# A change to a kernel

A Trainium2 kernel in raw Bass. Each change is traced through the code before it is run; then its result is given, and at the end why.

## The inputs

From the reference program:

~~~python
D_MODEL = 1024
BATCH = 1
SEQ = 1024
DEPTH = 1
DEC_BATCH = 1
DEC_SEQ = 32
PAST_LEN = 2048
CHUNK = 64
D_MIX = D_MODEL
D_MLSTM = D_MIX // 2
N_MLSTM_HEADS = 4
DH = D_MLSTM // N_MLSTM_HEADS
D_POOL = D_MIX - D_MLSTM
POOL_WINDOWS = (2, 4, 8, 16)
N_POOL_GROUPS = len(POOL_WINDOWS)
D_POOL_GROUP = D_POOL // N_POOL_GROUPS
POOL_STATE = max(POOL_WINDOWS) - 1
D_IN = 4 * D_MLSTM + 2 * N_MLSTM_HEADS + D_POOL
N_EXPERT_GROUPS = 4
EXPERTS_PER_GROUP = 4
N_EXPERTS = N_EXPERT_GROUPS * EXPERTS_PER_GROUP
TOP_K_INNER = 2
D_EXPERT = 512
EPS = 1e-6
M_INIT = -1e30
kernel_name = "hymba_mlstm_multipool_hiermoe_stream_step"
_drawn_inputs = setup_inputs
def setup_inputs(seed: int = 0) -> dict:
    key = jax.random.key(seed)
    ks = jax.random.split(key, 24)
    f32 = jnp.float32
    H = N_MLSTM_HEADS
    def nrm(k, shape, scale):
        return jax.random.normal(k, shape, f32) * scale
    b_gates = jnp.concatenate([nrm(ks[8], (DEPTH, H), 0.1),
                               jnp.linspace(3.0, 6.0, H, dtype=f32)[None, :] + nrm(ks[9], (DEPTH, H), 0.1)], axis=-1)
    return {
        'x_prompt': nrm(ks[0], (BATCH, SEQ, D_MODEL), 1.0),
        'x_sample': nrm(ks[1], (DEC_BATCH, DEC_SEQ, D_MODEL), 1.0),
        'state_mlstm_C': nrm(ks[2], (DEPTH, DEC_BATCH, H, DH, DH), 0.05),
        'state_mlstm_n': nrm(ks[3], (DEPTH, DEC_BATCH, H, DH), 0.05),
        'state_mlstm_m': nrm(ks[4], (DEPTH, DEC_BATCH, H), 1.0),
        'cache_pool': nrm(ks[5], (DEPTH, DEC_BATCH, POOL_STATE, D_POOL), 1.0),
        'norm1_g': 1.0 + nrm(ks[6], (DEPTH, D_MODEL), 0.02),
        'w_in': nrm(ks[7], (DEPTH, D_MODEL, D_IN), D_MODEL ** -0.5),
        'b_gates': b_gates,
        'mh_norm_g': 1.0 + nrm(ks[10], (DEPTH, D_MLSTM), 0.02),
        'pool_w': nrm(ks[11], (DEPTH, N_POOL_GROUPS, D_POOL_GROUP, D_POOL_GROUP), D_POOL_GROUP ** -0.5),
        'pool_scale': 1.0 + nrm(ks[12], (DEPTH, D_POOL), 0.1),
        'w_out': nrm(ks[13], (DEPTH, D_MIX, D_MODEL), D_MIX ** -0.5),
        'norm2_g': 1.0 + nrm(ks[14], (DEPTH, D_MODEL), 0.02),
        'w_router_group': nrm(ks[15], (DEPTH, D_MODEL, N_EXPERT_GROUPS), D_MODEL ** -0.5),
        'b_router_group': nrm(ks[16], (DEPTH, N_EXPERT_GROUPS), 0.01),
        'w_router_expert': nrm(ks[17], (DEPTH, D_MODEL, N_EXPERTS), D_MODEL ** -0.5),
        'b_router_expert': nrm(ks[18], (DEPTH, N_EXPERTS), 0.01),
        'w_gate': nrm(ks[19], (DEPTH, N_EXPERTS, D_MODEL, D_EXPERT), D_MODEL ** -0.5),
        'w_up': nrm(ks[20], (DEPTH, N_EXPERTS, D_MODEL, D_EXPERT), D_MODEL ** -0.5),
        'w_down': nrm(ks[21], (DEPTH, N_EXPERTS, D_EXPERT, D_MODEL), D_EXPERT ** -0.5),
        'norm_f_g': 1.0 + nrm(ks[22], (D_MODEL,), 0.02),
    }
def setup_inputs(seed=0):
    import zlib
    import numpy as np
    out = dict(_drawn_inputs(seed))
    spreads = {}
    factors = {'mh_norm_g': 3.517,
     'b_router_group': 5.02,
     'b_router_expert': 25.015,
     'norm_f_g': 8.017,
     'norm2_g': 3.296}
    for name, (base, spread) in spreads.items():
        noise = np.random.default_rng([zlib.crc32(name.encode()), seed]).standard_normal(out[name].shape)
        drawn = base * np.exp(spread * noise) if base else spread * noise
        out[name] = jnp.asarray(drawn.astype(out[name].dtype))
    for name, factor in factors.items():
        out[name] = (out[name] * factor).astype(out[name].dtype)
    return out
~~~

## The kernel

This version passes the check below. Parts that the changes do not touch are left out, as marked.

~~~python
import concourse.bass as bass
from concourse import mybir
from contextlib import ExitStack
def hymba_step(nc, x_prompt, x_sample, state_C, state_n, state_m, cache_pool, norm1_g, w_in, b_gates,
               mh_norm_g, pool_w, pool_scale, w_out, norm2_g, w_rg, b_rg, w_re, b_re,
               w_gate, w_up, w_down, norm_f_g,
               y_prompt, y_sample, C_prompt, n_prompt, m_prompt, pool_prompt,
               C_sample, n_sample, m_sample, pool_sample):
    F32, I32, U32 = mybir.dt.float32, mybir.dt.int32, mybir.dt.uint32
    ALU, ACT, AX = mybir.AluOpType, mybir.ActivationFunctionType, mybir.AxisListType
    P = 128
    D = x_prompt.shape[2]
    SEQ, DEC = x_prompt.shape[1], x_sample.shape[1]
    H, DH = state_C.shape[2], state_C.shape[3]
    DM = H * DH
    NG, GW = pool_w.shape[1], pool_w.shape[2]
    HIST = cache_pool.shape[2]
    DIN = w_in.shape[2]
    NE, FE = w_gate.shape[1], w_gate.shape[3]
# ... lines 20 to 23 left out
    KD = D // P
    KF = FE // P
    NT = SEQ // P + 1
    LAST = NT - 1
    DECP = 1
    TILE = [0, NT - 1] + list(range(1, NT - 1))
    ROWS = [DEC if t == DECP else P for t in range(NT)]
    START = [TILE[t] * P for t in range(NT)]
# ... lines 32 to 34 left out
    Q0, K0, V0, O0, G0, U0 = 0, DM, 2 * DM, 3 * DM, 4 * DM, 4 * DM + 2 * H
    NP, RP, NQ = 5, 30, 4
    BLOCK = NP * RP
    PIECE = D // NQ
    MAXB = -(-TOK // BLOCK)
    CAP = MAXB * BLOCK
    NB = NE + (2 * TOK - NE) // BLOCK
# ... lines 42 to 45 left out
    KH, FH = KD // 2, KF // 2
    ids_d = nc.dram_tensor("ids_d", [TABLE, 1], I32).ap()
    h2_d = nc.dram_tensor("h2_d", [TOK, D], F32).ap()
    x1_d = nc.dram_tensor("x1_d", [TOK, D], F32).ap()
    YROWS = -(-NB * BLOCK // P) * P
    ye_d = nc.dram_tensor("ye_d", [YROWS, D], F32).ap()
    ctx = ExitStack()
    with ctx:
        def sb(name, shape, dt=F32):
            return ctx.enter_context(nc.sbuf_tensor(name, shape, dt))
        def sem(name):
            return ctx.enter_context(nc.semaphore(name))
        win = sb("win", [P, KD * DIN])
        win_v = win[:, :].rearrange("p (k n) -> p k n", k=KD)
        wg = win[:, 0:KD * FE].rearrange("p (k f) -> p k f", k=KD)
        wu = win[:, KD * FE:2 * KD * FE].rearrange("p (k f) -> p k f", k=KD)
        wd = win[:, 2 * KD * FE:2 * KD * FE + KF * D].rearrange("p (k d) -> p k d", k=KF)
        wout = sb("wout", [P, KD, D])
        xbuf = sb("xbuf", [P, 4, D])
        xn = sb("xn", [P, D])
        hT = sb("hT", [P, KD, PAIR])
        xn2 = sb("xn2", [P, D])
        h2T = sb("h2T", [P, KD, P])
# ... lines 69 to 71 left out
        sig = sb("sig", [P, 2, DM])
# ... lines 73 to 80 left out
        mixT = sb("mixT", [P, KD, P])
        Cp = sb("Cp", [P, H, V1])
        Cs = sb("Cs", [P, H, V1])
        wr = sb("wr", [P, KD, NR])
# ... lines 85 to 97 left out
        g1 = sb("g1", [P, KD])
        g2 = sb("g2", [P, KD])
        g2m = sb("g2m", [P, KD])
        qcol = sb("qcol", [P, 1], I32)
        psc = sb("psc", [P, NG])
        bgt = sb("bgt", [P, 2 * H])
        brt = sb("brt", [P, NR])
        mhg = sb("mhg", [P, DM])
# ... lines 106 to 109 left out
        sm = sb("sm", [P, 96])
# ... lines 111 to 130 left out
        gates = sb("gates", [P, 2, NT])
# ... lines 132 to 134 left out
        picks = sig[:, 0, 0:NT * NE].rearrange("p (t e) -> p t e", t=NT)
        tabi = sb("tabi", [1, 2 * (NB + 1) + 1], I32)
        off = 2 * KD * FE + KF * D
        xg = wout[:, 0:2, :].rearrange("p a b -> p (a b)")[:, 0:NP * PIECE].rearrange("p (a d) -> p a d", a=NP)
        xgT = wout[:, 2:4, :].rearrange("p a b -> p (a b)")[:, 0:KD * NP * 32].rearrange(
            "p (k a i) -> p k a i", k=KD, a=NP)
        yrow = wout[:, 4:6, :].rearrange("p a b -> p (a b)")[:, 0:NP * PIECE].rearrange("p (a d) -> p a d", a=NP)
        hid = win[:, off:off + KF * BLOCK].rearrange("p (k n) -> p k n", k=KF)
        off += KF * BLOCK
        sgl = win[:, off:off + 2 * BLOCK].rearrange("p (k n) -> p k n", k=2)
        off += 2 * BLOCK
# ... lines 146 to 148 left out
        RING = 4
        ya = [win[:, (2 * i) * D:(2 * i + 1) * D] for i in range(RING)]
        yb = [win[:, (2 * i + 1) * D:(2 * i + 2) * D] for i in range(RING)]
        nfg = win[:, 14 * D:15 * D]
        yo = [win[:, (15 + i) * D:(16 + i) * D] for i in range(2)]
        scrap = win[:, 17 * D:18 * D]
        xa = [xn[:, :], xn2[:, :]] + [m[:, :, :].rearrange("p k t -> p (k t)")[:, 0:D] for m in (hT, h2T, mixT)]
        xa += [xbuf[:, t % 4, :] for t in range(NT - 4, NT)]
        B = [ctx.enter_context(nc.psum_tensor(f"bank{i}", [P, 512], F32)) for i in range(8)]
        def bank(i, rows, a, b):
            return B[i][0:rows, 0:a * b].rearrange("p (a b) -> p a b", a=a)
        x_in = [sem(f"x_in{i}") for i in range(4)]
# ... lines 161 to 167 stand in the diff
                 "state_ready", "hv_ready", "hs0", "hm_ready", "hmt2_done", "mixa_ready", "u_done",
                 "u_ready", "dlt_ready", "pm_done", "mixb_ready", "out0_done", "out_done", "x1_ready", "rs20",
                 "xn2_ready", "x1_stored", "h2_stored", "h2T_done", "h2T_ready", "lo_done",
                 "lo_read", "rexp_in", "rexp", "route_ready", "rank_done", "rank_read", "slot_ready",
                 "scat0", "scat1", "hist_done", "hist_ready", "ul_ready", "ulT_done", "ul_out",
                 "stores", "table_ready"]
        S = {n: sem(n) for n in names}
        gathered = sem("gathered")
        yrows = [[sem(f"yrows{n}{b}") for b in range(RING)] for n in range(2)]
# ... lines 177 to 183 left out
        mixed, fs0, yo_ready, back = sem("mixed"), sem("fs0"), sem("yo_ready"), sem("back")
        def hT_of(t, k):
            return hT[:, k, P:PAIR] if t == DECP else hT[:, k, 0:P]
# ... lines 187 to 192 left out
        def pair_of(which, t, n):
            b3, b1 = PAIRED[which]
            c0, c1 = (P, PAIR) if t == DECP else (0, P)
            return (B[b3][:, 0:3 * PAIR].rearrange("p (a b) -> p a b", a=3)[:, :, c0:c1] if n == 0
                    else B[b1][:, 0:PAIR].rearrange("p (a b) -> p a b", a=1)[:, :, c0:c1])
        def turn_a(t):
            return 2 + t % 2
        def turn_b(t):
# ... lines 201 to 206 stand in the diff
        SMALL, LATE = 6, 8
        @block.sync
        def _(sp):
            def load_x(t):
                src = x_prompt[0, START[t]:START[t] + P, :] if t != DECP else x_sample[0, :, :]
                sp.dma_start(xbuf[0:ROWS[t], t % 4, :], src).then_inc(x_in[t % 4], 16)
            load_x(0)
# ... lines 214 to 221 stand in the diff
            small(mhg[:, :], mh_norm_g[0:1, :].broadcast_to([P, DM]))
            small(cach, cache_pool[0, 0])
            small(m0s[:, :], state_m[0, 0:1, :].rearrange("a h -> h a"))
            small(Cs[:, :, 0:DH], state_C[0, 0].rearrange("h d v -> d h v"))
            small(Cs[:, :, DH:V1], state_n[0, 0:1].rearrange("a h d -> d h a"))
            load_x(2)
            def late(dst, src):
                sp.dma_start(dst, src, allow_slow_non_contiguous=True).then_inc(S["late_in"], 16)
# ... lines 230 to 241 left out
            def load_gate_up(e, half):
                for n, (dst, src) in enumerate(((wg, w_gate), (wu, w_up))):
                    sp.dma_start(dst[:, half * KH:(half + 1) * KH, :],
                                 src[0, bass.ds(e, 1), :, :].rearrange(
                                     "a (p k) f -> p (a k) f", p=P)[:, half * KH:(half + 1) * KH, :]
                                 ).then_inc(w_loaded[2 * half + n], 16)
            def load_down(e, half):
                sp.dma_start(wd[:, half * FH:(half + 1) * FH, :],
# ... lines 250 to 253 left out
            for t in range(NT):
                R = ROWS[t]
                if t < FILL:
                    yz = ye_d[t * YROWS // FILL:(t + 1) * YROWS // FILL, :].rearrange("r (a b) -> (r a) b", b=P)
                    n = YROWS // FILL * (D // P) // P
# ... lines 259 to 283 left out
            sp.dma_start(nfg, norm_f_g.rearrange("(a d) -> a d", a=1).broadcast_to([P, D])).then_inc(back, 16)
# ... lines 285 to 289 left out
            for t in range(NT - 4):
                sp.dma_start(xa[t][0:ROWS[t], :], x1_d[START[t]:START[t] + ROWS[t], :]).then_inc(back, 16)
# ... lines 292 to 312 left out
        def _(pool):
            step = [0]
            def link(ins):
                step[0] += 1
                ins.then_inc(S["pool_step"], 1)
                pool.wait_ge(S["pool_step"], step[0])
# ... lines 319 to 336 left out
            for q in range(NQ):
                link(g.memset(qcol[32 * q:32 * q + 32, :], q))
            link(g.iota(ioi[:, :], pattern=[[1, 64]], base=0, channel_multiplier=0))
            g.iota(tokid[:, :], pattern=[[NQ * P, NT]], base=0, channel_multiplier=NQ).then_inc(S["consts"], 1)
            def carry_wait():
                g.tensor_tensor(pad[:, 1:2], pad[:, 0:1], pad[:, 0:1], ALU.mult).then_inc(carried, 1)
            def pool_mean(t):
# ... lines 344 to 354 left out
                link(g.tensor_tensor(sA[:, :, 0:R + 14], cur[:, :, 0:R + 14], cur[:, :, 1:R + 15], ALU.add))
                link(g.tensor_tensor(sB[:, 1:, 0:R + 12], sA[:, 1:, 0:R + 12], sA[:, 1:, 2:R + 14], ALU.add))
                link(g.tensor_tensor(sA[:, 2:, 0:R + 8], sB[:, 2:, 0:R + 8], sB[:, 2:, 4:R + 12], ALU.add))
                link(g.tensor_tensor(sB[:, 3:, 0:R], sA[:, 3:, 0:R], sA[:, 3:, 8:R + 8], ALU.add))
# ... lines 359 to 391 left out
            h2_q = h2_d.rearrange("t (q d) -> (t q) d", q=NQ)
# ... lines 393 to 397 left out
            def load_ids(row):
                src = ids_d[bass.ds(row, 32 * NP), :].rearrange("(i a) o -> i (a o)", a=NP)
                pool.dma_start(idraw, src.unsqueeze(0).broadcast_to([NQ, 32, NP])).then_inc(ids_in, 16)
            def add_quarter():
                g.tensor_tensor(idt, idraw, qcol[:, :].broadcast_to([P, NP]), ALU.add).then_inc(carried, 1)
# ... lines 403 to 420 left out
            pool.wait_ge(y_stored, 16 * NQ * nblocks + 16 * NQ)
# ... lines 422 to 425 left out
            for t in range(NT):
                R = ROWS[t]
                if t >= RING:
                    pool.wait_ge(mixed, 2 * (t - RING + 1))
                for n, dst in enumerate((ya, yb)):
                    g.indirect_dma_start(out=dst[t % RING][0:R, :], out_offset=None, in_=ye_d,
                                         in_offset=bass.IndirectOffsetOnAxis(
                                             ap=yslot[0:R, n, t:t + 1].bitcast(U32), axis=0)
                                         ).then_inc(yrows[n][t % RING], 16)
        @block.scalar
        def _(act):
            step = [0]
            def link(ins):
                step[0] += 1
                ins.then_inc(S["act_step"], 1)
                act.wait_ge(S["act_step"], step[0])
            a = nc.scalar
            def rsqrt_start(src, rows, c, n, scale, done):
                link(a.activation(sm[0:rows, c:c + n], src, ACT.Ln, bias=epst[0:rows, :], scale=scale))
                a.activation(sm[0:rows, c + n:c + 2 * n], sm[0:rows, c:c + n], ACT.Exp, scale=-0.5).then_inc(S[done], 1)
            def norm_in(t):
                R = ROWS[t]
                act.wait_ge(x_in[t % 4], 16 * (t // 4 + 1))
                after(act, "xn_ready", t)
                after(act, "xT_done", t)
                link(a.activation(xn[0:R, :], xbuf[0:R, t % 4, :], ACT.Square, accum_out=sm[0:R, 0:1]))
                rsqrt_start(sm[0:R, 0:1], R, 1, 1, 1.0 / D, "rs0")
            def v_o(t):
                R, b = ROWS[t], t % 2
                after(act, "v_done", t + 1)
                a.activation(vaug[0:R, b, :, 0:DH], bank(turn_a(t), R, H, DH), ACT.Copy).then_inc(S["v_ready"], 1)
# ... lines 457 to 463 stand in the diff
                after(act, "hmt_ready", t + 1)
                after(act, "num_done", t)
                for h in range(H):
                    last = a.activation(dexp[0:R, h, 0:R], bank(4, R, H, R)[:, h], ACT.Exp, bias=hmt[0:R, h:h + 1])
                last.then_inc(S["d_ready"], 1)
            def route_exps(t):
                R = ROWS[t]
                after(act, "rexp_in", t + 1)
                a.activation(rt[0:R, 24:28], rt[0:R, 20:24], ACT.Exp, accum_out=rt[0:R, 28:29])
                a.activation(rt[0:R, 30:31], rt[0:R, 29:30], ACT.Exp).then_inc(S["rexp"], 1)
            def q_k_pair():
                for which, (dst, name, scale) in enumerate(((qT, "q", 1.0), (kT, "k", DH ** -0.5))):
                    after(act, name + "_done", 2)
                    for t in (0, DECP):
                        R, b = ROWS[t], t % 2
                        a.activation(dst[:, b, 0:3, 0:R], pair_of(which, t, 0), ACT.Copy, scale=scale)
                        a.activation(dst[:, b, 3:4, 0:R], pair_of(which, t, 1), ACT.Copy, scale=scale
# ... lines 481 to 487 left out
            def q_k(t):
                R, b = ROWS[t], t % 2
                after(act, "q_done", t + 1)
                a.activation(qT[:, b, :, 0:R], bank(turn_a(t), P, H, R), ACT.Copy).then_inc(S["q_ready"], 1)
                after(act, "k_done", t + 1)
                a.activation(kT[:, b, :, 0:R], bank(turn_b(t), P, H, R), ACT.Copy, scale=DH ** -0.5).then_inc(S["k_ready"], 1)
            def gates_u(t):
                R, b = ROWS[t], t % 2
                after(act, "gz_ready", t + 1)
                a.activation(sm[0:R, 60:64], sm[0:R, 56:60], ACT.Exp, scale=-1.0).then_inc(S["gexp"], 1)
                after(act, "gu1", t + 1)
                a.activation(sm[0:R, 68:72], sm[0:R, 64:68], ACT.Ln).then_inc(S["gln"], 1)
# ... lines 500 to 506 left out
            def head_norm(t):
                R = ROWS[t]
                after(act, "hv_ready", t + 1)
                for h in range(H):
                    link(a.activation(nsb[0:R, h, 0:DH], isb[0:R, h, 0:DH], ACT.Square, accum_out=sm[0:R, 16 + h:17 + h]))
                rsqrt_start(sm[0:R, 16:20], R, 20, H, 1.0 / DH, "hs0")
            def head_exps(t):
# ... lines 514 to 516 left out
                a.activation(HM[32:32 + H, 0:R], A4[:, 0:R], ACT.Exp, bias=mprev)
                a.activation(HM[64:64 + H, 0:R], mrun[:, t % 2, 0:R], ACT.Exp, scale=-1.0)
                a.activation(HM[96:96 + H, 0:R], HM[0:H, 0:R], ACT.Exp, bias=A4[:, R - 1:R])
                a.activation(dec1[:, :], A4[:, R - 1:R], ACT.Exp, bias=mprev).then_inc(S["hexp"], 1)
            def mix_a(t):
                R = ROWS[t]
                after(act, "hmt2_done", t + 1)
                a.activation(mixT[:, 0:H, 0:R], bank(4, P, H, R), ACT.Copy).then_inc(S["mixa_ready"], 1)
            def norm_2(t):
# ... lines 526 to 530 left out
                link(a.activation(xn2[0:R, :], xbuf[0:R, t % 4, :], ACT.Square, accum_out=sm[0:R, 8:9]))
                rsqrt_start(sm[0:R, 8:9], R, 9, 1, 1.0 / D, "rs20")
# ... lines 533 to 569 left out
            for signal, credit in ((silu_ready, 4), (y_stored, 16 * NQ)):
                act.sem_inc(signal, credit)
            with act.Fori(1, nblocks + 1) as j:
                for f in range(KF):
                    act.wait_ge(gu_done, 4 * j + (f + 1))
                    act.wait_ge(hid_ready, 4 * j + max(f - 1, 0))
                    a.activation(sgl[:, f % 2, :], B[GB[f]][:, 0:BLOCK], ACT.Silu).then_inc(silu_ready, 1)
                act.wait_ge(y_ready, 3 * j + 3)
                rows = ye_d[bass.ds(j * BLOCK - BLOCK, BLOCK), :].rearrange("(i a) d -> i a d", a=NP)
                for q in range(NQ):
                    act.dma_start(rows[:, :, q * PIECE:(q + 1) * PIECE], yrow[32 * q:32 * q + RP, :, :]).then_inc(y_stored, 16)
            act.wait_ge(y_stored, 16 * NQ * nblocks + 16 * NQ)
            for t in range(NT):
                R = ROWS[t]
                act.wait_ge(mixed, 2 * (t + 1))
# ... lines 585 to 587 left out
                link(a.activation(scrap[0:R, :], xa[t][0:R, :], ACT.Square, accum_out=sm[0:R, c:c + 1]))
                link(a.activation(sm[0:R, c + 1:c + 2], sm[0:R, c:c + 1], ACT.Ln, bias=epst[0:R, :], scale=1.0 / D))
                a.activation(sm[0:R, c + 2:c + 3], sm[0:R, c + 1:c + 2], ACT.Exp, scale=-0.5).then_inc(fs0, 1)
        @block.vector
        def _(dve):
            step = [0]
            def link(ins):
                step[0] += 1
                ins.then_inc(S["dve_step"], 1)
                dve.wait_ge(S["dve_step"], step[0])
# ... lines 598 to 600 left out
            def newton(rows, ss, y0, c, n, scale):
                t1, t2 = sm[0:rows, c:c + n], sm[0:rows, c + n:c + 2 * n]
                link(v.tensor_scalar(t1, ss, scale, EPS, ALU.mult, ALU.add))
                link(v.tensor_tensor(t2, y0, y0, ALU.mult))
                link(v.tensor_tensor(t2, t2, t1, ALU.mult))
                link(v.tensor_scalar(t2, t2, -0.5, 1.5, ALU.mult, ALU.add))
                link(v.tensor_tensor(t1, t2, y0, ALU.mult))
                return t1
            def norm_x(t):
                R = ROWS[t]
                after(dve, "rs0", t + 1)
                r = newton(R, sm[0:R, 0:1], sm[0:R, 2:3], 3, 1, 1.0 / D)
                after(dve, "xT_done", t)
                v.tensor_scalar(xn[0:R, :], xbuf[0:R, t % 4, :], r, None, ALU.mult).then_inc(S["xn_ready"], 1)
            def h_evac(t):
# ... lines 616 to 620 left out
                for n in range(2):
                    last = v.tensor_tensor(hT[:, 4 * n:4 * n + 4, c:c + R], bank(n, P, 4, R),
                                           wide(g1[:, 4 * n:4 * n + 4], [P, 4, R]), ALU.mult)
                last.then_inc(S["hT_ready"], 1)
            def h2_evac(t):
# ... lines 626 to 628 left out
                for n in range(2):
                    last = v.tensor_tensor(h2T[:, 4 * n:4 * n + 4, 0:R], bank(h2_bank(t, n), P, 4, R),
                                           wide(g2[:, 4 * n:4 * n + 4], [P, 4, R]), ALU.mult)
                last.then_inc(S["h2T_ready"], 1)
            def sigmoid_o(t):
                R, b = ROWS[t], t % 2
                after(dve, "eo_ready", t + 1)
                link(v.tensor_scalar(sig[0:R, b, :], sig[0:R, b, :], 1.0, None, ALU.add))
                link(v.reciprocal(sig[0:R, b, :], sig[0:R, b, :]))
                link(v.tensor_tensor(sig[0:R, b, :], sig[0:R, b, :], mhg[0:R, :], ALU.mult))
            def mix_start(t):
# ... lines 640 to 642 left out
                v.tensor_copy(hmt[0:R, :], B[7][0:R, 0:P]).then_inc(S["hmt_ready"], 1)
                after(dve, "dec_done", t + 1)
                v.tensor_copy(dcy[:, :], B[0][:, 0:H]).then_inc(S["dcy_ready"], 1)
                after(dve, "kt_done", t + 1)
                dve.wait_ge(S["hmt_ready"], t + 1)
# ... lines 648 to 652 left out
            def logits(t):
                R = ROWS[t]
                after(dve, "lo_done", t + 1)
                v.tensor_tensor(rt[0:R, 0:NR], B[7][0:R, 0:NR], brt[0:R, :], ALU.add).then_inc(S["lo_read"], 1)
                dve.wait_ge(S["lo_read"], t + 1)
            def first_max(R, src, mx, onehot, tmp):
                link(v.tensor_reduce(out=mx, in_=src, axis=AX.X, op=ALU.max))
                link(v.tensor_tensor(tmp, src, mx.broadcast_to([R, 4]), ALU.is_equal))
                link(v.scalar_tensor_tensor(out=tmp, in0=tmp, scalar=-8.0, in1=iof[0:R, 0:4], op0=ALU.mult, op1=ALU.add))
                link(v.tensor_reduce(out=rt[0:R, 159:160], in_=tmp, axis=AX.X, op=ALU.min))
                link(v.tensor_tensor(onehot, tmp, rt[0:R, 159:160].broadcast_to([R, 4]), ALU.is_equal))
            def routing(t):
# ... lines 665 to 669 left out
                mg, m1, m2 = rt[0:R, 56:57], rt[0:R, 57:58], rt[0:R, 58:59]
# ... lines 671 to 676 left out
                link(v.tensor_reduce(out=les, in_=cube.rearrange("p (e g) -> p e g", e=EPG), axis=AX.X, op=ALU.add))
                first_max(R, les, m1, oh1, tmp)
                link(v.scalar_tensor_tensor(out=les2, in0=oh1, scalar=M_INIT, in1=les, op0=ALU.mult, op1=ALU.add))
                first_max(R, les2, m2, oh2, tmp)
                v.tensor_tensor(rt[0:R, 29:30], m2, m1, ALU.subtract).then_inc(S["rexp_in"], 1)
# ... lines 682 to 684 left out
                v.tensor_tensor(oh[0:R, t, 2, :], oh[0:R, t, 0, :], oh[0:R, t, 1, :], ALU.add).then_inc(S["route_ready"], 1)
                after(dve, "rexp", t + 1)
                link(v.scalar_tensor_tensor(out=rt[0:R, 60:61], in0=rt[0:R, 30:31], scalar=1.0, in1=rt[0:R, 28:29],
                                            op0=ALU.add, op1=ALU.mult))
                link(v.reciprocal(gates[0:R, 0, t:t + 1], rt[0:R, 60:61]))
                link(v.tensor_tensor(gates[0:R, 1, t:t + 1], gates[0:R, 0, t:t + 1], rt[0:R, 30:31], ALU.mult))
            def places(t):
# ... lines 692 to 694 left out
                link(v.tensor_tensor(place, B[7][0:R, 0:NE], cnt[0:R, :], ALU.add))
                link(v.tensor_tensor(place, place, ecap[0:R, :], ALU.add))
                v.tensor_tensor(cnt[:, :], B[7][:, NE:2 * NE], cnt[:, :], ALU.add).then_inc(S["rank_read"], 1)
                for n in range(2):
                    link(v.tensor_tensor(rt[0:R, 96 + 16 * n:112 + 16 * n], oh[0:R, t, n, :], place, ALU.mult))
                    link(v.tensor_reduce(out=slotf[0:R, n, t:t + 1], in_=rt[0:R, 96 + 16 * n:112 + 16 * n], axis=AX.X, op=ALU.add))
                v.tensor_copy(slots[0:R, :, t:t + 1], slotf[0:R, :, t:t + 1]).then_inc(S["slot_ready"], 1)
            def numerators(t):
# ... lines 703 to 706 left out
                h3 = B[6][0:R, 0:3 * V1].rearrange("p (a b) -> p a b", a=3)
                link(v.tensor_tensor(isb[0:R, 0:3, :], bank(4, R, 3, V1), wide(inter[:, 0:3], [R, 3, V1]), ALU.mult))
                link(v.tensor_tensor(isb[0:R, 3:4, :], h3[:, 0:1], wide(inter[:, 3:4], [R, 1, V1]), ALU.mult))
                v.tensor_tensor(nsb[0:R, 0:3, :], bank(5, R, 3, V1), isb[0:R, 0:3, :], ALU.add)
                v.tensor_tensor(nsb[0:R, 3:4, :], h3[:, 1:2], isb[0:R, 3:4, :], ALU.add).then_inc(S["nsb_ready"], 1)
                st = Cs if t == DECP else Cp
                for h in range(H):
                    src = B[6][:, 2 * V1:3 * V1] if h == 3 else bank(1, P, 3, V1)[:, h]
                    last = v.scalar_tensor_tensor(out=st[:, h, :], in0=st[:, h, :], scalar=dcy[:, h:h + 1], in1=src,
                                                  op0=ALU.mult, op1=ALU.add)
                last.then_inc(S["state_ready"], 1)
            def gate_logs(t):
                R = ROWS[t]
# ... lines 720 to 727 stand in the diff
                after(dve, "gexp", t + 1)
                v.tensor_scalar(u, e, 1.0, None, ALU.add).then_inc(S["gu1"], 1)
                dve.wait_ge(S["gu1"], t + 1)
                link(v.scalar_tensor_tensor(out=nd, in0=u, scalar=1.0, in1=e, op0=ALU.subtract, op1=ALU.subtract))
                link(v.reciprocal(ru, u))
                link(v.tensor_tensor(nd, nd, ru, ALU.mult))
                after(dve, "gln", t + 1)
# ... lines 735 to 740 stand in the diff
                dve.wait_ge(S["nsb_ready"], t + 1)
                raw = nsb[0:R, :, DH:V1]
                link(v.scalar_tensor_tensor(out=den.unsqueeze(2), in0=raw, scalar=-1.0, in1=raw, op0=ALU.mult, op1=ALU.max))
                link(v.tensor_tensor(den, den, hmt[0:R, 64:64 + H], ALU.max))
                link(v.reciprocal(den, den))
                v.tensor_tensor(isb[0:R, :, 0:DH], nsb[0:R, :, 0:DH], wide(den, [R, H, DH]), ALU.mult).then_inc(S["hv_ready"], 1)
                after(dve, "hs0", t + 1)
                r = newton(R, sm[0:R, 16:20], sm[0:R, 24:28], 28, H, 1.0 / DH)
                link(v.tensor_tensor(isb[0:R, :, 0:DH], isb[0:R, :, 0:DH], wide(r, [R, H, DH]), ALU.mult))
                v.tensor_tensor(isb[0:R, :, 0:DH], isb[0:R, :, 0:DH], sig[0:R, b, :].rearrange("p (h d) -> p h d", h=H),
                                ALU.mult).then_inc(S["hm_ready"], 1)
            def scans(t):
# ... lines 753 to 755 left out
                v.tensor_copy(gt[:, :, 0:R], B[7][0:H, 0:2 * P].rearrange("p (a b) -> p a b", a=2)[:, :, 0:R]
# ... lines 757 to 759 left out
                link(v.tensor_tensor_scan(bcs[:, 0:R], ones[0:H, 0:R], lf, 0.0, ALU.mult, ALU.add))
                link(v.tensor_tensor_scan(mrun[:, b, 0:R], lf, gi, mprev, ALU.add, ALU.max))
# ... lines 762 to 775 left out
            def residual(t):
                R = ROWS[t]
                for n, (name, b) in enumerate((("out0_done", turn_a(t)), ("out_done", turn_b(t)))):
                    after(dve, name, t + 1)
                    v.tensor_tensor(xbuf[0:R, t % 4, 512 * n:512 * n + 512], B[b][0:R, :],
                                    xbuf[0:R, t % 4, 512 * n:512 * n + 512], ALU.add).then_inc(S["x1_ready"], 1)
            def norm_x1(t):
                R = ROWS[t]
                after(dve, "rs20", t + 1)
                r = newton(R, sm[0:R, 8:9], sm[0:R, 10:11], 11, 1, 1.0 / D)
# ... lines 786 to 801 left out
            for i in range(NT + 2):
# ... lines 803 to 811 left out
                    places(LAST - 1)
                    norm_x1(LAST)
                    continue
                if i + 1 < NT:
                    norm_x(i + 1)
                if i + 1 == DECP:
                    h_evac(DECP)
                if i == 1:
# ... lines 820 to 825 stand in the diff
                    mix_start(i - 1)
# ... lines 827 to 834 stand in the diff
                    mix_b(i - 1)
                    numerators(i - 1)
                if i == 0:
                    after(dve, "hist_done", 1)
                    v.tensor_copy(hist_s[:, :, :], bank(3, P, NG, HIST)).then_inc(S["hist_ready"], 1)
                if i < NT:
                    gate_logs(i)
                if 1 <= i <= NT:
# ... lines 843 to 851 left out
            for n in range(2):
                last = v.tensor_copy(uout[:, n, :], B[4 + n][0:HIST, :])
            last.then_inc(S["ul_out"], 1)
            NJ = NB + 1
            dve.wait_ge(S["rank_read"], NT)
            nb, ci, bs = (tabs[:, c * NE:(c + 1) * NE] for c in range(3))
            big = tabs[:, 3 * NE:3 * NE + NE * MAXB].rearrange("p (e k) -> p e k", e=NE)
            link(v.tensor_scalar(rt[:, 0:MAXB], iof[:, 0:MAXB], float(BLOCK), None, ALU.mult))
            link(v.tensor_tensor(big, wide(cnt[:, :], [P, NE, MAXB]), rt[:, 0:MAXB].unsqueeze(1).broadcast_to([P, NE, MAXB]), ALU.is_gt))
            link(v.tensor_reduce(out=nb, in_=big, axis=AX.X, op=ALU.add))
            link(v.tensor_scalar(nb[:, 0:1], nb[:, 0:1], 1.0, None, ALU.max))
            link(v.tensor_tensor_scan(ci, ones[:, 0:NE], nb, 0.0, ALU.mult, ALU.add))
            link(v.tensor_tensor(bs, ci, nb, ALU.subtract))
            link(v.scalar_tensor_tensor(out=rowof[:, :], in0=bs, scalar=float(BLOCK), in1=ecap[:, :], op0=ALU.mult, op1=ALU.subtract))
# ... lines 866 to 869 left out
            link(v.tensor_reduce(out=ej, in_=tab[:, :, :], axis=AX.X, op=ALU.add))
# ... lines 871 to 873 left out
            link(v.tensor_reduce(out=bj, in_=tab[:, :, :], axis=AX.X, op=ALU.add))
            link(v.tensor_tensor(rj, jj, bj, ALU.subtract))
            link(v.tensor_scalar(rj, rj, float(BLOCK), None, ALU.mult))
            link(v.scalar_tensor_tensor(out=rj, in0=ej, scalar=float(CAP), in1=rj, op0=ALU.mult, op1=ALU.add))
# ... lines 878 to 882 left out
            def gather_turn(j):
                dve.wait_ge(gathered, 16 * NP * j)
                v.transpose(xgT.rearrange("p k a i -> p a k i"), xg.rearrange("p a (i k) -> p a k i", k=KD)).then_inc(xt_raw, 1)
                dve.wait_ge(xt_raw, j)
                flat = xgT.rearrange("p k a i -> p k (a i)")
                v.tensor_tensor(flat, flat, wide(g2m[:, :], [P, KD, NP * 32]), ALU.mult).then_inc(gx_ready, 1)
            def y_window(b, n):
                at = B[b][:, 0:n * BLOCK]
                return bass.AP(at.tensor, at.offset, [list(at.ap[0]), [BLOCK, n], [RP, NP], [1, 32]])
# ... lines 892 to 895 left out
            for n in range(2):
                link(v.tensor_tensor(picks, oh[:, :, n, :], rowof[:, :].unsqueeze(1).broadcast_to([P, NT, NE]), ALU.mult))
                link(v.tensor_reduce(out=rt[:, NT * n:NT * n + NT], in_=picks, axis=AX.X, op=ALU.add))
            link(v.tensor_tensor(slotf[:, :, :], slotf[:, :, :], rt[:, 0:2 * NT].rearrange("p (a t) -> p a t", a=2), ALU.add))
            v.tensor_copy(yslot[:, :, :], slotf[:, :, :]).then_inc(S["yslot_ready"], 1)
            with dve.Fori(1, nblocks + 1) as j:
                for f in range(KF):
                    dve.wait_ge(silu_ready, 4 * j + (f + 1))
                    v.tensor_tensor(hid[:, f, :], B[GB[f]][:, BLOCK:2 * BLOCK], sgl[:, f % 2, :],
                                    ALU.mult).then_inc(hid_ready, 1)
                dve.wait_ge(gu_done, 4 * j + 4)
                gather_turn(j + 1)
# ... lines 908 to 925 stand in the diff
                dve.wait_ge(fs0, t + 1)
                r = newton(R, sm[0:R, c:c + 1], sm[0:R, c + 2:c + 3], c + 3, 1, 1.0 / D)
                if t >= 2:
                    dve.wait_ge(y_out[b], 16 * (t // 2))
                v.scalar_tensor_tensor(out=yo[b][0:R, :], in0=xa[t][0:R, :], scalar=r, in1=nfg[0:R, :],
                                       op0=ALU.mult, op1=ALU.mult).then_inc(yo_ready, 1)
            dve.wait_ge(back, 16 * (NT - 3))
            for t in range(NT + 1):
# ... lines 934 to 938 left out
        def _(pe):
            def mm(out, lhsT, rhs, first=True, last=True):
                return nc.tensor.matmul(out, lhsT, rhs, start=first, stop=last)
            def transposed(b, src, rows, name, n=4, sems=S):
                for k in range(n):
                    ins = nc.tensor.transpose(bank(b, P, n, rows)[:, k], src[:, k * P:(k + 1) * P], ident[0:rows, 0:rows])
# ... lines 945 to 959 left out
                if t == LAST - 1:
                    after(pe, "x1_ready", 2 * t + 2)
                else:
                    after(pe, "mixb_ready", t + 1)
                    after(pe, "state_ready", t + 1)
                transposed(h2_bank(t, 0), xn2[0:R, 0:512], R, None)
                transposed(h2_bank(t, 1), xn2[0:R, 512:1024], R, "h2T_done")
            def rows_by(b, t, c, w, name):
                R = ROWS[t]
# ... lines 969 to 974 stand in the diff
                    for k in range(KD):
                        last = mm(bank(b, P, 4, R)[:, n], win_v[:, k, c + n * P:c + (n + 1) * P], hT[:, k, 0:R],
                                  k == 0, k == KD - 1)
                last.then_inc(S[name], 1)
            def cols_by_pair(which, c, name):
                for n in range(4):
                    out = B[PAIRED[which][0]][:, n * PAIR:(n + 1) * PAIR] if n < 3 else B[PAIRED[which][1]][:, 0:PAIR]
                    for k in range(KD):
                        last = mm(out, win_v[:, k, c + n * P:c + (n + 1) * P], hT[:, k, :], k == 0, k == KD - 1)
                last.then_inc(S[name], 2)
            def mix_start(t):
                R, b = ROWS[t], t % 2
                if t == 0:
                    after(pe, "q_ready", 2)
                    after(pe, "k_ready", 2)
                    after(pe, "u_ready", 2)
                after(pe, "hexp", t + 1)
                after(pe, "lo_read", t - 1 if t == LAST else t)
                if t == LAST:
# ... lines 994 to 999 stand in the diff
                after(pe, "dec4_ready", t + 1)
                after(pe, "h2T_ready", t - 1 if t == LAST else t)
                after(pe, "hT_ready", min(t + 2, NT))
                after(pe, "mixb_ready", t)
                mm(B[0][:, 0:H], ones[0:H, :], dec4[:, :]).then_inc(S["dec_done"], 1)
                after(pe, "hist_ready", 1)
                after(pe, "k_ready", t + 1)
                after(pe, "nsb_ready", t)
                for h in range(H):
                    last = mm(bank(5, R, H, R)[:, h], kT[:, b, h, 0:R], qT[:, b, h, 0:R])
# ... lines 1010 to 1014 left out
            def mix_sums(t):
                R, b = ROWS[t], t % 2
                st = Cs if t == DECP else Cp
                h3 = B[6][:, 0:3 * V1].rearrange("p (a b) -> p a b", a=3)
                after(pe, "kw_ready", t + 1)
                after(pe, "d_ready", t + 1)
                for h in range(H):
                    mm(h3[0:R, 0] if h == 3 else bank(4, R, 3, V1)[:, h], qT[:, b, h, 0:R], st[:, h, :])
                after(pe, "pt_ready", t + 1)
                for h in range(H):
                    last = mm(h3[0:R, 1] if h == 3 else bank(5, R, 3, V1)[:, h], dexp[0:R, h, 0:R], vaug[0:R, b, h, :])
                last.then_inc(S["num_done"], 1)
                after(pe, "h2T_ready", t - 1 if t == LAST else t)
                for h in range(H):
# ... lines 1029 to 1037 stand in the diff
                    return
                after(pe, "q_ready", t + 1)
                cols_by(turn_a(t), t, U0, "u_done")
# ... lines 1041 to 1046 stand in the diff
            def pool_mix(t):
                R = ROWS[t]
                after(pe, "dlt_ready", t + 1)
                after(pe, "dcy_ready", t + 1)
                for n in range(NG):
                    last = mm(bank(0, P, NG, R)[:, n], poolw[:, n, :], dlt[:, n, 0:R])
                last.then_inc(S["pm_done"], 1)
            def out_of_pool(t, i):
                R = ROWS[t]
                after(pe, "mixb_ready", t + 1)
                after(pe, "k_ready", min(i + 1, NT))
                if i == DECP:
                    after(pe, "v_ready", 2)
                    after(pe, "eo_ready", 2)
# ... lines 1061 to 1064 left out
                for n, b in enumerate((turn_a(t), turn_b(t))):
                    if n == 1:
                        after(pe, "u_ready", min(i + 1, NT))
                    for k in range(H, KD):
                        mm(B[b][0:R, :], mixT[:, k, 0:R], wout[:, k, 512 * n:512 * n + 512], k == H, False)
# ... lines 1070 to 1076 left out
            def out_of_heads(t):
                R = ROWS[t]
                after(pe, "mixa_ready", t + 1)
                for n, (b, name) in enumerate(((turn_a(t), "out0_done"), (turn_b(t), "out_done"))):
                    for k in range(H):
                        last = mm(B[b][0:R, :], mixT[:, k, 0:R], wout[:, k, 512 * n:512 * n + 512], False, k == H - 1)
                    last.then_inc(S[name], 1)
            def router(t):
# ... lines 1085 to 1087 left out
                after(pe, "rank_read", t)
                after(pe, "hmt_ready", NT if t == LAST - 1 else min(t + 1, NT))
                for k in range(KD):
                    last = mm(B[7][0:R, 0:NR], h2T[:, k, 0:R], wr[:, k, :], k == 0, k == KD - 1)
                last.then_inc(S["lo_done"], 1)
            def ranks(t):
                R = ROWS[t]
                after(pe, "route_ready", t + 1)
                after(pe, "hmt_ready", min(t + 2, NT))
                mm(B[7][0:R, 0:NE], ustrict[0:R, 0:R], oh[0:R, t, 2, :])
                mm(B[7][:, NE:2 * NE], ones[0:R, :], oh[0:R, t, 2, :]).then_inc(S["rank_done"], 1)
            after(pe, "ident_ready", 1)
            x_transposes(0)
            for i in range(NT + 2):
# ... lines 1102 to 1112 left out
                if i < NT:
                    after(pe, "hT_ready", i + 1)
                    after(pe, "k_ready", i)
                    after(pe, "x1_ready", max(2 * i - 3, 0))
                    after(pe, "win_v", 16)
                    if i == 1:
                        after(pe, "hist_ready", 1)
                    rows_by(turn_a(i), i, V0, DM, "v_done")
                if i == 0:
                    x_transposes(DECP)
                if 2 <= i:
                    h2_transposes(i - 2)
                if i < NT:
# ... lines 1126 to 1132 stand in the diff
                    mix_start(i - 1)
                if i == 0:
                    after(pe, "hT_ready", 2)
                    after(pe, "win_q", 16)
                    cols_by_pair(0, Q0, "q_done")
                    after(pe, "win_k", 16)
                    cols_by_pair(1, K0, "k_done")
                    after(pe, "v_ready", 1)
                    after(pe, "eo_ready", 1)
                if DECP < i < NT:
                    after(pe, "win_q", 16)
                    after(pe, "v_ready", i + 1)
                    cols_by(turn_a(i), i, Q0, "q_done")
                    after(pe, "win_k", 16)
                    after(pe, "eo_ready", i + 1)
                    cols_by(turn_b(i), i, K0, "k_done")
                if i == 0:
                    after(pe, "consts", 1)
                    after(pe, "small_in", 16 * SMALL)
# ... lines 1152 to 1162 left out
                if i < NT:
                    after(pe, "win_gu", 16)
# ... lines 1165 to 1175 left out
            after(pe, "mixa_ready", NT)
            after(pe, "nsb_ready", NT)
            for n in range(2):
                for c in range(NG):
                    last = nc.tensor.transpose(B[4 + n][0:HIST, c * GW:(c + 1) * GW], ulast[:, n, c, :], ident[:, :])
            last.then_inc(S["ulT_done"], 1)
            after(pe, "ul_out", 1)
            after(pe, "rank_read", NT)
            mm(B[7][:, 2 * BLOCK:2 * BLOCK + 2], ident[:, :], ident[:, 0:2])
# ... lines 1185 to 1188 left out
            with pe.Fori(1, nblocks + 1) as j:
                pe.wait_ge(gx_ready, j)
                for half in range(2):
                    for f in range(KF):
                        for n, w in enumerate((wg, wu)):
                            if f == 0:
                                pe.wait_ge(w_loaded[2 * half + n], 16 * j)
                            for k in range(half * KH, (half + 1) * KH):
                                last = mm(B[GB[f]][:, n * BLOCK:(n + 1) * BLOCK].rearrange("p (a i) -> p a i", a=NP),
                                          w[:, k, f * P:(f + 1) * P], xgT[:, k, :, 0:RP], n == 0 and k == 0,
                                          n == 1 and k == KD - 1)
                        if half == 1:
                            last.then_inc(gu_done, 1)
                    if half == 0:
                        last.then_inc(gu_half, 1)
                pe.wait_ge(y_ready, 3 * j)
                for half in range(2):
                    pe.wait_ge(hid_ready, 4 * j + FH * (half + 1))
                    pe.wait_ge(w_loaded[4 + half], 16 * j)
# ... lines 1208 to 1214 stand in the diff
                    if half == 0:
                        last.then_inc(d0_used, 1)
_INS = ['x_prompt', 'x_sample', 'state_mlstm_C', 'state_mlstm_n', 'state_mlstm_m', 'cache_pool', 'norm1_g', 'w_in',
        'b_gates', 'mh_norm_g', 'pool_w', 'pool_scale', 'w_out', 'norm2_g', 'w_router_group', 'b_router_group',
        'w_router_expert', 'b_router_expert', 'w_gate', 'w_up', 'w_down', 'norm_f_g']
def kernel(**inputs):
    import numpy as _np
    import concourse.bacc as _bacc
# ... lines 1223 to 1241 left out
~~~

## The check

Each version is built for the chip and then run in the instruction-level simulator with its race detector on. The run must end, and the outputs must be finite and agree with the reference within bounds. A version can fail by a data race, a semaphore race, a deadlock, NaN or inf, wrong values, a read of memory that it has not written, or a refusal by the build. The simulator fills memory that was never written with NaN and refuses most reads of bytes that still belong to an earlier tile.

## Change 1, to the kernel above

~~~diff
--- before.py
+++ after.py
@@ -161,7 +161,7 @@
         names = ["win_v", "win_o", "win_q", "win_k", "win_gu", "wout_in", "g1_in", "ident_ready", "yslot_ready", "small_in", "late_in", "ids_zeroed", "ye_zeroed",
                  "consts", "pool_step", "act_step", "dve_step",
                  "rs0", "xn_ready", "xT_done", "hT_ready", "v_done", "v_ready", "o_done", "eo_ready",
-                 "sig_ready", "q_done", "q_ready", "k_done", "k_ready", "g_done", "gz_ready",
+                 "sig_ready", "q_done", "q_ready", "k_done", "k_ready", "g_read", "gz_ready",
                  "gexp", "gu1", "gln", "gl_ready", "gT_done", "gT_read", "scan_ready", "hexp",
                  "hmT_done", "hmt_ready", "dec4_ready", "dec_done", "dcy_ready", "abc_done", "d_ready", "st_done",
                  "p_ready", "pt_ready", "kt_done", "kw_ready", "num_done", "upd_done", "nsb_ready",
@@ -201,6 +201,9 @@
             return 3 - t % 2
         def h2_bank(t, n):
             return (turn_a(t), turn_b(t))[n] if t == LAST - 1 else n
+        OG = (DM + 2 * H) // 2
+        def turn_g(t):
+            return 7 if t == 0 else 4
         def after(eng, name, count):
             eng.wait_ge(S[name], count)
         block = ctx.enter_context(nc.Block())
@@ -214,8 +217,9 @@
             load_x(1)
             w_src = w_in[0, :, :].rearrange("(k p) n -> p k n", p=P)
             for c, name in ((V0, "win_v"), (O0, "win_o"), (Q0, "win_q"), (K0, "win_k")):
-                sp.dma_start(win_v[:, :, c:c + DM], w_src[:, :, c:c + DM]).then_inc(S[name], 16)
-            sp.dma_start(win_v[:, :, G0:DIN], w_src[:, :, G0:DIN]).then_inc(S["win_gu"], 16)
+                w = U0 - O0 if c == O0 else DM
+                sp.dma_start(win_v[:, :, c:c + w], w_src[:, :, c:c + w]).then_inc(S[name], 16)
+            sp.dma_start(win_v[:, :, U0:DIN], w_src[:, :, U0:DIN]).then_inc(S["win_gu"], 16)
             def small(dst, src):
                 sp.dma_start(dst, src, allow_slow_non_contiguous=True).then_inc(S["small_in"], 16)
             small(bgt[:, :], b_gates[0:1, :].broadcast_to([P, 2 * H]))
@@ -457,7 +461,9 @@
                 after(act, "o_done", t + 1)
                 if t >= 2:
                     after(act, "hm_ready", t - 1)
-                a.activation(sig[0:R, b, :], B[turn_b(t)][0:R, :], ACT.Exp, scale=-1.0).then_inc(S["eo_ready"], 1)
+                a.activation(sig[0:R, b, 0:OG], B[turn_b(t)][0:R, 0:OG], ACT.Exp, scale=-1.0)
+                a.activation(sig[0:R, b, OG:DM], B[turn_g(t)][0:R, 0:DM - OG], ACT.Exp, scale=-1.0
+                             ).then_inc(S["eo_ready"], 1)
             def decay_matrix(t):
                 R = ROWS[t]
                 after(act, "abc_done", t + 1)
@@ -720,8 +726,6 @@
                 gz, az, e, u, lnu = (sm[0:R, c:c + n] for c, n in ((48, 8), (56, 4), (60, 4), (64, 4), (68, 4)))
                 nd, ru = sm[0:R, 72:76], sm[0:R, 76:80]
                 z = gz[:, H:2 * H]
-                after(dve, "g_done", t + 1)
-                link(v.tensor_tensor(gz, B[7][0:R, 0:2 * H], bgt[0:R, :], ALU.add))
                 v.scalar_tensor_tensor(out=az, in0=z, scalar=-1.0, in1=z, op0=ALU.mult, op1=ALU.max).then_inc(S["gz_ready"], 1)
                 after(dve, "gT_done", t)
                 link(v.tensor_copy(glg[0:R, 0:H], gz[:, 0:H]))
@@ -735,6 +739,11 @@
                 link(v.tensor_tensor(nd, lnu, nd, ALU.subtract))
                 v.scalar_tensor_tensor(out=glg[0:R, H:2 * H], in0=z, scalar=0.0, in1=nd, op0=ALU.min,
                                        op1=ALU.subtract).then_inc(S["gl_ready"], 1)
+            def gate_read(t):
+                R = ROWS[t]
+                after(dve, "o_done", t + 1)
+                v.tensor_tensor(sm[0:R, 48:56], B[turn_g(t)][0:R, DM - OG:OG], bgt[0:R, :], ALU.add).then_inc(S["g_read"], 1)
+                dve.wait_ge(S["g_read"], t + 1)
             def head_out(t):
                 R, b = ROWS[t], t % 2
                 den = sm[0:R, 88:92]
@@ -820,6 +829,10 @@
                     after(dve, "late_in", 16 * LATE)
                 if 2 <= i:
                     h2_evac(i - 2)
+                if i == 0:
+                    after(dve, "small_in", 16 * SMALL)
+                if i < NT:
+                    gate_read(i)
                 if 2 <= i:
                     logits(i - 2)
                 if 1 <= i <= NT:
@@ -827,8 +840,6 @@
                 if 2 <= i:
                     routing(i - 2)
                     places(i - 2)
-                if i == 0:
-                    after(dve, "small_in", 16 * SMALL)
                 if i < NT:
                     sigmoid_o(i)
                 if 1 <= i <= NT:
@@ -908,18 +919,14 @@
                 dve.wait_ge(y_stored, 16 * NQ * j)
                 for n, (b, m0, m1) in enumerate(YB):
                     dve.wait_ge(dn_done, 3 * j + (n + 1))
-                    v.transpose(yrow[:, :, 32 * m0:32 * m1].rearrange("p a (m i) -> p m a i", i=32),
+                    v.transpose(yrow.rearrange("p a (i m) -> p m a i", m=KD)[:, m0:m1],
                                 y_window(b, m1 - m0)).then_inc(y_ready, 1)
             def combine(t):
                 R = ROWS[t]
                 for n, src in enumerate((ya, yb)):
                     dve.wait_ge(yrows[n][t % RING], 16 * (t // RING + 1))
-                    for q in range(NQ):
-                        xq = xa[t][0:R, :].rearrange("p (m q i) -> p m q i", m=KD, q=NQ)[:, :, q, :]
-                        yq = src[t % RING][0:R, q * PIECE:(q + 1) * PIECE].rearrange("p (m i) -> p m i", m=KD)
-                        last = v.scalar_tensor_tensor(out=xq, in0=yq, scalar=gates[0:R, n, t:t + 1], in1=xq,
-                                                      op0=ALU.mult, op1=ALU.add)
-                    last.then_inc(mixed, 1)
+                    v.scalar_tensor_tensor(out=xa[t][0:R, :], in0=src[t % RING][0:R, :], scalar=gates[0:R, n, t:t + 1],
+                                           in1=xa[t][0:R, :], op0=ALU.mult, op1=ALU.add).then_inc(mixed, 1)
                     dve.wait_ge(mixed, 2 * t + n + 1)
             def norm_out(t):
                 R, b, c = ROWS[t], t % 2, 8 * (t % 2)
@@ -969,6 +976,17 @@
                 for k in range(KD):
                     last = mm(B[b][0:R, 0:w], hT_of(t, k), win_v[:, k, c:c + w], k == 0, k == KD - 1)
                 last.then_inc(S[name], 1)
+            def o_and_gates(t):
+                R = ROWS[t]
+                for k in range(KD):
+                    mm(B[turn_b(t)][0:R, 0:OG], hT_of(t, k), win_v[:, k, O0:O0 + OG], k == 0, k == KD - 1)
+                if t >= 2:
+                    after(pe, "mixa_ready", t - 1)
+                elif t == 1:
+                    after(pe, "q_ready", 2)
+                for k in range(KD):
+                    last = mm(B[turn_g(t)][0:R, 0:OG], hT_of(t, k), win_v[:, k, O0 + OG:U0], k == 0, k == KD - 1)
+                last.then_inc(S["o_done"], 1)
             def cols_by(b, t, c, name):
                 R = ROWS[t]
                 for n in range(4):
@@ -994,6 +1012,8 @@
                     after(pe, "rank_read", t - 1)
                 nc.tensor.transpose(B[7][0:R, 0:P], HM[:, 0:R], ident[:, :]).then_inc(S["hmT_done"], 1)
                 after(pe, "mixa_ready", t)
+                after(pe, "eo_ready", min(t + 2, NT))
+                after(pe, "g_read", min(t + 2, NT))
                 for h in range(H):
                     last = mm(bank(4, R, H, R)[:, h], sel[:, h, 0:R], A4[:, 0:R])
                 last.then_inc(S["abc_done"], 1)
@@ -1029,9 +1049,6 @@
                     last = mm(h3[:, 2] if h == 3 else bank(1, P, 3, V1)[:, h], kw[0:R, h, :], vaug[0:R, b, h, :])
                 last.then_inc(S["upd_done"], 1)
             def gates_u(t):
-                after(pe, "rank_read", max(t - 1, 0))
-                after(pe, "hmt_ready", t)
-                rows_by(7, t, G0, 2 * H, "g_done")
                 if t == 0:
                     cols_by_pair(2, U0, "u_done")
                 if t <= DECP:
@@ -1041,6 +1058,8 @@
             def gate_transposes(t):
                 R = ROWS[t]
                 after(pe, "gl_ready", t + 1)
+                after(pe, "rank_read", max(t - 1, 0))
+                after(pe, "hmt_ready", t)
                 for n in range(2):
                     last = nc.tensor.transpose(B[7][0:H, n * P:n * P + R], glg[0:R, n * H:(n + 1) * H], ident[0:R, 0:R])
                 last.then_inc(S["gT_done"], 1)
@@ -1126,7 +1145,7 @@
                     after(pe, "win_o", 16)
                     after(pe, "u_ready", 2 if i == 1 else i)
                     after(pe, "x1_ready", 2 * max(i - 1, 0))
-                    rows_by(turn_b(i), i, O0, DM, "o_done")
+                    o_and_gates(i)
                 if 2 <= i:
                     router(i - 2)
                 if 1 <= i <= NT:
@@ -1208,7 +1227,7 @@
                     for n, (b, m0, m1) in enumerate(YB):
                         for m in range(m0, m1):
                             for k in range(half * FH, (half + 1) * FH):
-                                last = mm(B[b][:, (m - m0) * BLOCK:(m - m0 + 1) * BLOCK], wd[:, k, m * P:(m + 1) * P],
+                                last = mm(B[b][:, (m - m0) * BLOCK:(m - m0 + 1) * BLOCK], wd[:, k, m:D:KD],
                                           hid[:, k, :], m == m0 and k == 0, m == m1 - 1 and k == KF - 1)
                         if half == 1:
                             last.then_inc(dn_done, 1)
~~~

### Trace

1. The hunks, in order.
 - Semaphore `g_done` becomes `g_read`.
 - New `OG` and `turn_g`: bank 7 for t=0, bank 4 otherwise.
 - `win_o` loads `O0:U0`; `win_gu` loads `U0:DIN`.
 - ACT `v_o` reads two banks into `sig`.
 - DVE `gate_logs` loses its PSUM read; new `gate_read` writes `sm[48:56]`.
 - The `small_in` wait moves earlier, in front of `gate_read(i)`.
 - `yrow` is written as `(i m)`; `combine` becomes one full-width operation.
 - PE gets `o_and_gates`; `mix_start` waits for `eo_ready` and `g_read`; `gates_u` loses two waits and a product; `gate_transposes` gains those waits.
 - The down weights become `wd[:, k, m:D:KD]`.

2. Widths. DM=512 and H=4, so OG=(512+8)/2=260. The first product takes columns O0..O0+260. The second takes O0+260..U0, and U0-O0=520 leaves 260. In bank `turn_g`, columns 0:252 are the remaining o values and 252:260 are the gates. `sig[OG:DM]` is 252 wide, matching `0:DM - OG`. `gate_read` takes `DM - OG:OG`, or 252:260, eight columns matching `bgt`. Each output fits a bank, and every k chain starts with k==0. No mismatch.

3. Weights. `U0 - O0` is 520, so `win_o` covers o and gates, and PE waits `win_o` 16 before `o_and_gates`. U is covered by `win_gu`. `bgt` arrives under `small_in`, whose wait now precedes `gate_read(0)`. `sigmoid_o` still follows it and needs `mhg`. All bytes have a writer before their first read.

4. Bank 7 at t=0. Could the second product land on live data? The old code wrote bank 7 in `gates_u(0)` with waits of value 0 and went straight to the u pair, so the printed code shows no earlier reader of bank 7. The next write is `gate_transposes(0)`. It waits `gl_ready` 1, which DVE raises after `gate_read(0)`. ACT's read is covered by `after(pe, "eo_ready", 1)` in the i==0 block. Both reads are retired.

5. Bank 4 at t=1. The product waits `q_ready` 2, and PE has already waited `u_ready` 2 and, before V, `k_ready` 1. Whether the k pair uses bank 4 depends on `PAIRED`, which is left out; the chosen wait fits bank 4 belonging to the q pair. After it, `mix_start(0)` writes bank 4 with `sel`, now behind `eo_ready` 2 and `g_read` 2.

6. Bank 4 at t=4 and the last t. `mixa_ready` 3 retires ACT's read for tile 2, the last use before `mix_start(3)`. That use follows tile 2's `numerators`, since head values come from `nsb`. `mix_start(3)` waits `eo_ready` 5 and `g_read` 5, exactly tile 4. For t=8, NT=9, `mix_start(7)` waits 9 and `mix_start(8)` waits min(10,9)=9. The final transposes into banks 4 and 5 follow `mixa_ready` NT. Counts agree.

7. Can the new waits close a cycle? At i, PE issues V(i), `h2_transposes(i-2)`, `o_and_gates(i)`, the router, then `mix_start(i-1)`. DVE issues `h2_evac(i-2)`, `gate_read(i)`, logits, then `mix_start(i-1)`. The orders match. `mixa_ready` i-1 adds nothing late: PE already waits `x1_ready` 2(i-1), whose residual needs `out_of_heads(i-2)`, which waits that same value. At i=0, DVE's `h_evac(1)` needs `x_transposes(DECP)`, issued before o. `eo_ready` i+1 needs ACT to run `v_o(i)` before `decay_matrix(i-1)`. ACT's loop is left out. `v_o(i)` needs products PE issues before `mix_start(i-1)`, and its `hm_ready` i-1 belongs to tile i-2, so the natural order has no cycle.

8. `sm[48:56]`. `gate_read(t)` overwrites values last used by `gate_logs(t-1)`, complete behind `gl_ready` and `gT_done`; ACT reads only 56:60 and 64:68 of that group. The new value is fenced by `dve.wait_ge(S["g_read"], t + 1)`. `az` follows much later. No stale scalar or operand.

9. Removed waits. `gates_u` no longer touches bank 7, so `rank_read` and `hmt_ready` move to the next bank 7 writer, `gate_transposes(t)`. For t=4 these are 3 and 4: ranks of tile 2 and the transpose of tile 3 have been read. The u product goes to `turn_a(t)` behind `q_ready`. Bank 7 stays guarded.

10. Two readers of one bank. ACT reads `B[turn_g(t)]` columns 0:252 and DVE reads 252:260; both wait only for `o_done` t+1. They may overlap on bank 4 in the same partitions. The PSUM page of the Trainium skill says reads against reads by two engines also raise a collision on hardware, with wrong data. Neither read changes memory, so no byte is disputed. It depends on whether the check treats two readers as a bank conflict; no printed line orders them. This remains a real exposure.

11. Down projection. `m:D:KD` with m=3 takes columns 3, 11, ..., 1019: 128 of them, stationary width 128. Output partition 32q+j holds column (32q+j)*8+m = 256q+8j+m. The 32×32 transpose moves j to the free axis in quadrant q, and `(i m)` places it at 8j+m. The DMA adds `q*PIECE`=256q. The row in `ye_d` is therefore in natural order, matching the plain `combine`. The dimensions m, a, i keep their sizes n, 5 and 32, and the step of 8 stays inside each row. The three `YB` writes cover disjoint m, and the DMA still waits 3j+3.

12. `combine`. `mixed` rises once per n, two per tile, as before. The operands are full SBUF rows of 1024, with out equal to in1 elementwise. The `mixed` wait orders n=0 before n=1. Values come out in reference order.

13. `v_o` runs two Exp ACTIVATEs into `sig` and increments `eo_ready` on the second. The Trainium skill calls ACT's queue strict FIFO; `eo_ready` on the second therefore stands behind the first. The first reads `turn_b`, whose next product waits `eo_ready`. The older `hm_ready` wait still precedes both `sig` writes.

14. Weighing. Index algebra, counts and bank turnover close. The riskiest new access is the second product into bank 4, closed against `mix_start` by the `eo_ready` and `g_read` waits. The unordered pair of reads in step 10 is the remaining candidate and would appear as a bank conflict; a deadlock through the unseen ACT order ranks below it. A pass is forecast because a race detector ordinarily needs a write on one side.

Verdict before the run: it passes the check (chance of passing: 69 in 100).

### Result

The version failed with a data race.

~~~text
PsumBankConflict: PSUM bank conflict (core 0): DVE READ(bank7) and the earlier Activation READ(bank7) both use PSUM bank 7, partitions 0-31, and nothing orders them: the earlier instruction is Activation instruction #10 and engine DVE is only synchronized with Activation instructions through #7.
Prior Instruction I-790 : ACT Activation out=[dt.float32@sig_set+260:[[1024, 128], [1, 252]]] in=[dt.float32@bank7_set:[[512, 128], [1, 252]], 0, -1, 0] func=ActivationFunctionType.Exp  update:S[eo_ready]++1
Current Instruction I-1533 : DVE TensorTensor wait:S[o_done]>=1 out=[dt.float32@sm_set+48:[[96, 128], [1, 8]]] in=[dt.float32@bank7_set+252:[[512, 128], [1, 8]], dt.float32@bgt_set:[[8, 128], [1, 8]]] op=AluOpType.add  update:S[g_read]++1
~~~

## Trying a fix

Step 10 found this fault: Activation's Exp of 252 columns (`I-790`, #10) and DVE's add of columns 252:260 (`I-1533`) wait only for `o_done`; DVE knows ACT through #7. `turn_g` makes it bank 7 at tile 0, bank 4 later. `gate_read` must wait for `eo_ready`.

~~~diff
--- before.py
+++ after.py
@@ -743,4 +743,5 @@
                 R = ROWS[t]
                 after(dve, "o_done", t + 1)
+                after(dve, "eo_ready", t + 1)
                 v.tensor_tensor(sm[0:R, 48:56], B[turn_g(t)][0:R, DM - OG:OG], bgt[0:R, :], ALU.add).then_inc(S["g_read"], 1)
                 dve.wait_ge(S["g_read"], t + 1)
~~~

`eo_ready` rises on the second Exp, so count t+1 retires ACT's read before DVE starts, on both banks. The new risk is a cycle through ACT's left-out loop. DVE's `head_out(t-2)`, which `hm_ready` needs, likely precedes `gate_read(t)`, and PE's `mix_start(t-1)` already needs `eo_ready` t+1, so none is expected. A hidden fault around bank 4 or the strided transpose remains possible, but a pass is likelier. Chance of passing: 80 in 100.

The patched version passed the check.

The pass confirms that `eo_ready` t+1 in front of `gate_read` orders the two reads on every tile that the check ran; the patched version was not run on a chip. It cures the fault and keeps the packed product. It gives up the overlap of DVE's gate read with both Exps of the same tile, the one on `turn_b(t)` included. The forecast's remark on ACT's loop and on `head_out` guessed at left-out lines.

## Why change 1 failed

The Trainium skill's PSUM page decides the case: two engines may not access one bank and 32-partition quadrant together, reads against reads included, even at disjoint columns. Before the change, DVE read the gates from bank 7 and ACT read o from `turn_b(t)`, so separate banks protected the pair.

A chip would be exposed too: that page measured ScalarE reads against VectorE reads raising `PSUM_COLLISION`, with mostly wrong data, when the streams overlap. This kernel on a chip: not run.

The trace in hindsight. Step 10 found the exact pair and cited the PSUM page's rule that reads against reads collide. Step 14 kept it as the remaining candidate but forecast a pass with "a race detector ordinarily needs a write on one side", a claim taken from no line and no page. The check as printed lists a data race without saying whether two readers of one PSUM bank count, but the page says to guard by bank and quadrant, not by address. The page settles the hazard on a chip before the run; that the detector reports it too is shown by the message.

Step 10's "Neither read changes memory, so no byte is disputed" was also beside the point, since the hazard is the access itself. The counts in steps 2 and 6 hold on a recount, such as 252:260 for the gates and `mixa_ready` 3 at t=4. The fallback in step 14, a deadlock through ACT's order, did not occur in the patched version.

To carry over. When a change packs results for two engines into one PSUM bank, in the same 32-partition quadrant, look for a semaphore that orders the two readers against each other, even if both only read and their columns are disjoint. A shared wait on the producing matmul does not order them.
